# Late layer-0 modulation vectors moved from a Vector/Pool multiply-accumulate to fp32 PE matmuls, with the planner's fp32 matmul cost revised

A Trainium2 kernel in Tile, reviewed for correctness before it was run.

## The reference

~~~python
import math
import jax, jax.numpy as jnp
from jax import lax
import numpy as np
D_MODEL = 1024
BATCH = 1
SEQ = 1024
DEPTH = 2
GRID_W = 64
CTX_LEN = 256
HEAD_DIM = 64
ROPE_THETA = 10000.0
EPS = 1e-6
Q_BLOCK = 128
A_Q_HEADS = 8
A_KV_HEADS = 2
A_WIDTH = A_Q_HEADS * HEAD_DIM
A_KV_WIDTH = A_KV_HEADS * HEAD_DIM
B_WIDTH = D_MODEL // 2
B_WINDOWS = (2, 4, 8, 16)
B_GROUPS = len(B_WINDOWS)
B_GROUP_W = B_WIDTH // B_GROUPS
EVEN_IN = A_WIDTH + 2 * A_KV_WIDTH + B_WIDTH
EVEN_MIX = A_WIDTH + B_WIDTH
C_Q_HEADS = 16
C_KV_HEADS = 4
C_WIDTH = C_Q_HEADS * HEAD_DIM
C_KV_WIDTH = C_KV_HEADS * HEAD_DIM
ODD_IN = C_WIDTH + 2 * C_KV_WIDTH
WINDOW = 128
N_SIDE = WINDOW // Q_BLOCK
BAND_BLOCKS = 2 * N_SIDE + 1
BAND_LEN = BAND_BLOCKS * Q_BLOCK
FFN_HIDDEN = int(math.ceil(8 * D_MODEL / 3 / 256)) * 256
N_EVEN = (DEPTH + 1) // 2
N_ODD = DEPTH // 2
kernel_name = "hybrid_dit_gqa_pool_swa_prefix"
def rmsnorm(x, g):
    xf = x.astype(jnp.float32)
    y = xf * lax.rsqrt(jnp.mean(xf * xf, axis=-1, keepdims=True) + EPS)
    return (y * g.astype(jnp.float32)).astype(x.dtype)
def modulate(x, g, shift, scale):
    return rmsnorm(x, g) * (1 + scale) + shift
def split_heads(t, h):
    return t.reshape(t.shape[0], t.shape[1], h, HEAD_DIM)
def axial_rope(x, rows, cols):
    hd = x.shape[-1]
    quarter = hd // 4
    freqs = ROPE_THETA ** (-jnp.arange(quarter, dtype=jnp.float32) / quarter)
    def rot(a, pos):
        ang = pos.astype(jnp.float32)[:, None] * freqs[None, :]
        cos = jnp.cos(ang)[None, :, None, :]
        sin = jnp.sin(ang)[None, :, None, :]
        a1, a2 = a[..., :quarter], a[..., quarter:]
        return jnp.concatenate([a1 * cos - a2 * sin, a2 * cos + a1 * sin], axis=-1)
    out = jnp.concatenate([rot(x[..., :hd // 2], rows), rot(x[..., hd // 2:], cols)], axis=-1)
    return out.astype(x.dtype)
def dense_gqa_blocks(q, k, v):
    B, S, H, hd = q.shape
    KV = k.shape[2]
    G = H // KV
    nb = S // Q_BLOCK
    scale = 1.0 / math.sqrt(hd)
    qb = q.reshape(B, nb, Q_BLOCK, KV, G, hd).transpose(1, 0, 2, 3, 4, 5)
    def one(qblk):
        s = jnp.einsum('bqkgd,btkd->bkgqt', qblk, k, preferred_element_type=jnp.float32) * scale
        p = jax.nn.softmax(s, axis=-1).astype(v.dtype)
        return jnp.einsum('bkgqt,btkd->bqkgd', p, v)
    o = lax.map(one, qb)
    return o.transpose(1, 0, 2, 3, 4, 5).reshape(B, S, H * hd)
def ctx_attention(q, k, v, sink=None):
    B, T, H, hd = q.shape
    KV = k.shape[2]
    G = H // KV
    scale = 1.0 / math.sqrt(hd)
    qg = q.reshape(B, T, KV, G, hd)
    s = jnp.einsum('bqkgd,btkd->bkgqt', qg, k, preferred_element_type=jnp.float32) * scale
    if sink is not None:
        s_sink = jnp.broadcast_to(sink.reshape(KV, G)[None, :, :, None, None].astype(jnp.float32),
                                  (B, KV, G, T, 1))
        s = jnp.concatenate([s, s_sink], axis=-1)
    p = jax.nn.softmax(s, axis=-1)
    if sink is not None:
        p = p[..., :-1]
    o = jnp.einsum('bkgqt,btkd->bqkgd', p.astype(v.dtype), v)
    return o.reshape(B, T, H * hd)
def window_gqa_blocks(q, k, v, k_ctx, v_ctx, sink):
    B, S, H, hd = q.shape
    KV = k.shape[2]
    G = H // KV
    C = k_ctx.shape[1]
    nb = S // Q_BLOCK
    scale = 1.0 / math.sqrt(hd)
    qb = q.reshape(B, nb, Q_BLOCK, KV, G, hd).transpose(1, 0, 2, 3, 4, 5)
    def band(t):
        tp = jnp.pad(t, ((0, 0), (WINDOW, WINDOW), (0, 0), (0, 0)))
        tp = tp.reshape(B, nb + 2 * N_SIDE, Q_BLOCK, KV, hd)
        tb = jnp.concatenate([tp[:, j:j + nb] for j in range(BAND_BLOCKS)], axis=2)
        return tb.transpose(1, 0, 2, 3, 4)
    kb, vb = band(k), band(v)
    n_i = jnp.arange(nb)[:, None, None]
    q_i = jnp.arange(Q_BLOCK)[None, :, None]
    k_j = jnp.arange(BAND_LEN)[None, None, :]
    qpos = n_i * Q_BLOCK + q_i
    kpos = n_i * Q_BLOCK - WINDOW + k_j
    mask = (kpos >= 0) & (kpos < S) & (jnp.abs(qpos - kpos) <= WINDOW)
    sink_l = sink.reshape(KV, G)[None, :, :, None, None].astype(jnp.float32)
    def one(args):
        qblk, kblk, vblk, m = args
        s_w = jnp.einsum('bqkgd,btkd->bkgqt', qblk, kblk, preferred_element_type=jnp.float32) * scale
        s_w = jnp.where(m[None, None, None], s_w, -jnp.inf)
        s_c = jnp.einsum('bqkgd,btkd->bkgqt', qblk, k_ctx, preferred_element_type=jnp.float32) * scale
        s_s = jnp.broadcast_to(sink_l, (B, KV, G, Q_BLOCK, 1))
        p = jax.nn.softmax(jnp.concatenate([s_w, s_c, s_s], axis=-1), axis=-1).astype(v.dtype)
        o = jnp.einsum('bkgqt,btkd->bqkgd', p[..., :BAND_LEN], vblk)
        o = o + jnp.einsum('bkgqt,btkd->bqkgd', p[..., BAND_LEN:BAND_LEN + C], v_ctx)
        return o
    o = lax.map(one, (qb, kb, vb, mask))
    return o.transpose(1, 0, 2, 3, 4, 5).reshape(B, S, H * hd)
def centred_mean(u, w):
    S = u.shape[1]
    cs = jnp.pad(jnp.cumsum(u.astype(jnp.float32), axis=1), ((0, 0), (1, 0), (0, 0)))
    t = jnp.arange(S)
    lo = jnp.clip(t - w // 2, 0, S)
    hi = jnp.clip(t + w - w // 2, 0, S)
    cnt = (hi - lo).astype(jnp.float32)
    return ((cs[:, hi] - cs[:, lo]) / cnt[None, :, None]).astype(u.dtype)
def pool_mixer(u, w_pool, pool_scale):
    B, S, _ = u.shape
    diffs = []
    for g, w in enumerate(B_WINDOWS):
        ug = u[..., g * B_GROUP_W:(g + 1) * B_GROUP_W]
        diffs.append(centred_mean(ug, w) - ug)
    d = jnp.stack(diffs, axis=2)
    y = jnp.einsum('bsgc,gcd->bsgd', d, w_pool).reshape(B, S, B_WIDTH)
    return y * pool_scale
def even_mixer(h, hc, w_in, w_out, q_gain, k_gain, w_pool, pool_scale, rows, cols, with_ctx):
    def project(t):
        p = t @ w_in
        q, k, v, u = jnp.split(p, [A_WIDTH, A_WIDTH + A_KV_WIDTH, A_WIDTH + 2 * A_KV_WIDTH], axis=-1)
        q = rmsnorm(split_heads(q, A_Q_HEADS), q_gain)
        k = rmsnorm(split_heads(k, A_KV_HEADS), k_gain)
        return q, k, split_heads(v, A_KV_HEADS), u
    q, k, v, u = project(h)
    qc, kc, vc, uc = project(hc)
    q = axial_rope(q, rows, cols)
    k = axial_rope(k, rows, cols)
    a = dense_gqa_blocks(q, jnp.concatenate([k, kc], axis=1), jnp.concatenate([v, vc], axis=1))
    b = pool_mixer(u, w_pool, pool_scale)
    y = jnp.concatenate([a, b], axis=-1) @ w_out
    yc = None
    if with_ctx:
        ac = ctx_attention(qc, kc, vc)
        bc = pool_mixer(uc, w_pool, pool_scale)
        yc = jnp.concatenate([ac, bc], axis=-1) @ w_out
    return y, yc
def odd_mixer(h, hc, w_in, w_out, sink, rows, cols, with_ctx):
    def project(t):
        p = t @ w_in
        q, k, v = jnp.split(p, [C_WIDTH, C_WIDTH + C_KV_WIDTH], axis=-1)
        return split_heads(q, C_Q_HEADS), split_heads(k, C_KV_HEADS), split_heads(v, C_KV_HEADS)
    q, k, v = project(h)
    qc, kc, vc = project(hc)
    q = axial_rope(q, rows, cols)
    k = axial_rope(k, rows, cols)
    y = window_gqa_blocks(q, k, v, kc, vc, sink) @ w_out
    yc = None
    if with_ctx:
        yc = ctx_attention(qc, kc, vc, sink) @ w_out
    return y, yc
def swiglu(h, w_in, w_out):
    g, u = jnp.split(h @ w_in, 2, axis=-1)
    return (jax.nn.silu(g) * u) @ w_out
def setup_inputs(seed: int = 0) -> dict:
    key = jax.random.key(seed)
    ks = jax.random.split(key, 24)
    D = D_MODEL
    def nrm(k, shape, std):
        return jax.random.normal(k, shape, dtype=jnp.float32) * std
    return {
        "x": nrm(ks[0], (BATCH, SEQ, D), 1.0),
        "c": nrm(ks[1], (BATCH, D), 1.0),
        "ctx": nrm(ks[2], (BATCH, CTX_LEN, D), 1.0),
        "c_ctx": nrm(ks[3], (D,), 1.0),
        "w_mod": nrm(ks[4], (DEPTH, D, 6 * D), 0.5 * D ** -0.5),
        "b_mod": nrm(ks[5], (DEPTH, 6 * D), 0.02),
        "g_pre_mix": 1.0 + nrm(ks[6], (DEPTH, D), 0.05),
        "g_post_mix": 1.0 + nrm(ks[7], (DEPTH, D), 0.05),
        "g_pre_ffn": 1.0 + nrm(ks[8], (DEPTH, D), 0.05),
        "g_post_ffn": 1.0 + nrm(ks[9], (DEPTH, D), 0.05),
        "we_in": nrm(ks[10], (N_EVEN, D, EVEN_IN), D ** -0.5),
        "we_out": nrm(ks[11], (N_EVEN, EVEN_MIX, D), EVEN_MIX ** -0.5),
        "we_q_gain": 1.0 + nrm(ks[12], (N_EVEN, HEAD_DIM), 0.05),
        "we_k_gain": 1.0 + nrm(ks[13], (N_EVEN, HEAD_DIM), 0.05),
        "we_pool": nrm(ks[14], (N_EVEN, B_GROUPS, B_GROUP_W, B_GROUP_W), B_GROUP_W ** -0.5),
        "we_pool_scale": 1.0 + nrm(ks[15], (N_EVEN, B_WIDTH), 0.1),
        "wo_in": nrm(ks[16], (N_ODD, D, ODD_IN), D ** -0.5),
        "wo_out": nrm(ks[17], (N_ODD, C_WIDTH, D), C_WIDTH ** -0.5),
        "wo_sink": nrm(ks[18], (N_ODD, C_Q_HEADS), 0.5),
        "w_ffn_in": nrm(ks[19], (DEPTH, D, 2 * FFN_HIDDEN), D ** -0.5),
        "w_ffn_out": nrm(ks[20], (DEPTH, FFN_HIDDEN, D), FFN_HIDDEN ** -0.5),
    }
def reference(x, c, ctx, c_ctx, w_mod, b_mod, g_pre_mix, g_post_mix, g_pre_ffn, g_post_ffn,
              we_in, we_out, we_q_gain, we_k_gain, we_pool, we_pool_scale,
              wo_in, wo_out, wo_sink, w_ffn_in, w_ffn_out):
    S = x.shape[1]
    ROWS = S // GRID_W
    rows = jnp.repeat(jnp.arange(ROWS, dtype=jnp.int32), GRID_W)
    cols = jnp.tile(jnp.arange(GRID_W, dtype=jnp.int32), ROWS)
    silu_c = jax.nn.silu(c)
    silu_cc = jax.nn.silu(c_ctx)
    for l in range(DEPTH):
        with_ctx = l < DEPTH - 1
        mod = (silu_c @ w_mod[l] + b_mod[l])[:, None, :]
        mod_c = (silu_cc @ w_mod[l] + b_mod[l])[None, None, :]
        sh_m, sc_m, gt_m, sh_f, sc_f, gt_f = jnp.split(mod, 6, axis=-1)
        csh_m, csc_m, cgt_m, csh_f, csc_f, cgt_f = jnp.split(mod_c, 6, axis=-1)
        h = modulate(x, g_pre_mix[l], sh_m, sc_m)
        hc = modulate(ctx, g_pre_mix[l], csh_m, csc_m)
        i = l // 2
        if l % 2 == 0:
            y, yc = even_mixer(h, hc, we_in[i], we_out[i], we_q_gain[i], we_k_gain[i],
                               we_pool[i], we_pool_scale[i], rows, cols, with_ctx)
        else:
            y, yc = odd_mixer(h, hc, wo_in[i], wo_out[i], wo_sink[i], rows, cols, with_ctx)
        x = x + gt_m * rmsnorm(y, g_post_mix[l])
        h = modulate(x, g_pre_ffn[l], sh_f, sc_f)
        x = x + gt_f * rmsnorm(swiglu(h, w_ffn_in[l], w_ffn_out[l]), g_post_ffn[l])
        if with_ctx:
            ctx = ctx + cgt_m * rmsnorm(yc, g_post_mix[l])
            hc = modulate(ctx, g_pre_ffn[l], csh_f, csc_f)
            ctx = ctx + cgt_f * rmsnorm(swiglu(hc, w_ffn_in[l], w_ffn_out[l]), g_post_ffn[l])
    return x
_drawn_inputs = setup_inputs
def setup_inputs(seed=0):
    import zlib
    import numpy as np
    out = dict(_drawn_inputs(seed))
    spreads = {}
    factors = {'g_pre_mix': 2.97,
     'g_post_mix': 2.736,
     'g_post_ffn': 2.822,
     'we_q_gain': 8.0,
     'we_k_gain': 8.0,
     'wo_sink': 64.0}
    for name, (base, spread) in spreads.items():
        noise = np.random.default_rng([zlib.crc32(name.encode()), seed]).standard_normal(out[name].shape)
        drawn = base * np.exp(spread * noise) if base else spread * noise
        out[name] = __import__('jax').numpy.asarray(drawn.astype(out[name].dtype))
    for name, factor in factors.items():
        out[name] = (out[name] * factor).astype(out[name].dtype)
    return out
~~~

## The kernel before

This version passed the check below.

Parts that the change does not touch are left out, as marked.

~~~python
from contextlib import ExitStack
import heapq
import numpy as np
import concourse.bass as bass
import concourse.tile as tile
from concourse import mybir
from concourse._compat import with_exitstack
F32 = mybir.dt.float32
F32R = mybir.dt.float32r
AF = mybir.ActivationFunctionType
ALU = mybir.AluOpType
AX = mybir.AxisListType
PSUM = bass.MemoryType.PSUM
DRAM = bass.MemoryType.DRAM
P = 128
D = 1024
KT = D // P
SEQ = 1024
CTX = 256
EPS = 1e-6
NH = 22
GRP = 2
BIG = 1.0e30
WINDOWS = (2, 4, 8, 16)
NQ, NS = 38, 19
AHEADS = (90, 60, 100, 90, 80)
AHEAD_OF = ((100, {'p': 2, 'Q': 2, 'S': 2}), (250, {'p': 0, 'Q': 10, 'S': 2}), (150, {'p': 2, 'Q': 6, 'S': 0}), (100, {'p': 2, 'Q': 10, 'S': 6}), (250, {'p': 1, 'Q': 4, 'S': 0}), (250, {'p': 1, 'Q': 4, 'S': 2}), (250, {'p': 1, 'Q': 4, 'S': 0}), (250, {'p': 1, 'Q': 4, 'S': 2}))
MODLATE = (2, 3, 4)
POOLE = 4
OUTM = ("0", "c")
OUTWP0 = 0
OUTWP = 0
OUTL = False
TAILX = (1, 3, 5, 7)
# ... lines 35 to 41 left out
REST = 1.0
WP7 = 0
SIZES = (2, 4, 4, 4, 4, 4), (2, 4, 4, 4, 4, 4), (4, 4, 4, 4, 6)
EARLY = 2
PSPL = True
POOLC = 2
SHARES = (0.9, 0.95, 0.9, 0.7)
KEPT = (5, 2), (7, 3)
POOLX = (1, 3, 5)
# ... lines 51 to 56 left out
CC = Chunk("cc", 256, 0, False)
class Plan:
    LAT = {
# ... lines 60 to 64 left out
    LAT_DMA = 1500
    SETS = {"Exp": (0,), "Tanh": (0, 18), "Sqrt": (3,), "Silu": (18,)}
    LOAD_WINDOW, WINDOW = 30000.0, 400000.0
# ... lines 68 to 74 left out
    def __init__(self, nc):
        E = self.Engine
        self.engines = [E(self, "PE", nc.tensor), E(self, "ACT", nc.scalar), E(self, "DVE", nc.vector),
                        E(self, "PL", nc.gpsimd), E(self, "SP", nc.sync)]
        self.times = None
        self.ops, self.hist, self.bias, self.phase, self.gate = [], {}, 0, 0, None
        self.tiles, self.tag_bufs = {}, {}
    @staticmethod
# ... lines 83 to 90 left out
    def region(self, a):
# ... lines 92 to 94 left out
        if a.space != DRAM:
            row = 1
            for s in shape[1:]:
                row *= s
            if a.space == PSUM:
                return ((0, P), (0, row))
            p, f = divmod(a.offset, row)
            return ((p, p + dims[0][1]), (f, f + 1 + sum((c - 1) * s for s, c in dims[1:])))
        box, off, step = [], a.offset, 1
# ... lines 104 to 116 left out
    def add(self, eng, op, args, kw):
# ... lines 118 to 120 left out
        if "out" not in kw:
            outs.append(rest.pop(0))
        if op == "tensor_tensor_reduce":
            outs.append(rest.pop())
        ins = [a for a in rest + ins if self.is_ap(a)]
        i = len(self.ops)
        deps, tiles = ({} if self.gate is None else {self.gate: False}), []
        for wr, lst in ((False, ins), (True, outs)):
            for a in lst:
                name = a.tensor.name
                r = self.region(a)
                h = self.hist.setdefault(name, ([], []))
                for w in ((False, True) if wr else (True,)):
                    for j, q in h[w]:
                        if j != i and self.meets(q, r):
                            deps[j] = deps.get(j, False) or w
                    if wr:
                        h[w][:] = [x for x in h[w] if not self.covers(r, x[1])]
                h[wr].append((i, r))
                bufs = getattr(getattr(a.tensor, "tag_meta", None), "bufs", None)
                if bufs is not None and a.space != DRAM and bufs > 1:
                    tag = a.tensor.tag
                    self.tag_bufs[tag] = bufs
                    self.tiles.setdefault(name, [tag, i, i, 0])[2] = i
                    if name not in tiles:
                        tiles.append(name)
        for n in tiles:
            self.tiles[n][3] += 1
        cost, fset = self.cost(eng.name, op, args, kw, outs, ins)
        load = eng.name == "SP" and all(a.space == DRAM for a in ins)
        if eng.name == "DVE":
            port = op != "stream_shuffle" and all(a.space != PSUM for a in ins + outs)
        else:
            port = eng.name == "PL" and op != "memset"
        self.ops.append((eng, op, args, kw, deps, tiles, cost, fset, i + self.bias, load, self.phase, port))
    def cost(self, e, op, args, kw, outs, ins):
        o = outs[0] if "out" in kw or e != "ACT" else args[0]
        if op == "dma_start":
            n = 4 * self.free(o) * list(o.ap)[0][1]
            return max(56.0, n / 360.0), None
        if e == "PE":
            mv = args[2]
            n = self.free(mv)
            if op == "transpose":
                return max(54.0, n / 1.2) + 2.7, None
            return max(104.0, n / 2.4 + 13.0) if mv.dtype == F32R else max(216.0, n / 0.6) + 2.7, None
        n = max(self.free(a) for a in ins + [o]) if ins else self.free(o)
        ps = any(a.space == PSUM for a in ins)
        ptr = any(self.free(a) == 1 for a in ins) and n > 1
        if e == "ACT":
            c = (51.0 if ins[0].space == PSUM else 93.0) + n / 1.2
            c += 93.0 * (self.is_ap(kw.get("bias")) or self.is_ap(kw.get("scale"))) + 93.0 * ("accum_out" in kw)
            return c, self.SETS.get(args[2].name)
        if e == "PL":
            return {"tensor_tensor": 160 + 2.13 * n, "tensor_scalar": 175 + 3.34 * n}.get(op, 40), None
        if op == "reciprocal":
            return 69 + 6.25 * n, None
        if op in ("tensor_copy", "tensor_scalar", "memset"):
            return 69 + 61 * ptr + n * (1.0417 if ps else 0.5208), None
        if op == "tensor_tensor_reduce":
            return 129 + 1.0417 * n, None
        return 69 + 61 * (ptr and op == "scalar_tensor_tensor") + 1.0417 * n, None
    def merge(self, *starts, share=1.0, rest=1.0):
        n = len(self.ops)
        for k, (a, b) in enumerate(zip(starts, starts[1:] + (n,))):
            f = (n - starts[0]) / (b - a) * (rest if k else share)
            for i in range(a, b):
                o = self.ops[i]
                self.ops[i] = o[:8] + (starts[0] + (o[8] - a) * f,) + o[9:]
    def settle(self):
        n = len(self.ops)
        at = [o[8] for o in self.ops]
        for i in range(n - 1, -1, -1):
            for j in self.ops[i][4]:
                at[j] = min(at[j], at[i])
        perm = sorted(range(n), key=lambda i: (at[i], i))
        new = {i: k for k, i in enumerate(perm)}
        ops = [self.ops[i] for i in perm]
        self.ops = [o[:4] + ({new[j]: w for j, w in o[4].items()},) + o[5:8] + (k,) + o[9:] for k, o in enumerate(ops)]
        span = {}
        for k, o in enumerate(self.ops):
            for t in o[5]:
                span.setdefault(t, [k, k])[1] = k
        for t, (a, b) in span.items():
            self.tiles[t][1:3] = a, b
    def layout(self):
        self.settle()
        ops, n = self.ops, len(self.ops)
        names = [e.name for e in self.engines]
        succ, npred = [[] for _ in range(n)], [0] * n
        for i, o in enumerate(ops):
            for j, w in o[4].items():
                succ[j].append((i, w))
# ... lines 214 to 221 left out
        for t, v in prof.items():
            assert v.max() <= self.tag_bufs[t], (t, int(v.max()), self.tag_bufs[t], int(v.argmax()))
        slots = {t: [0.0] * b for t, b in self.tag_bufs.items()}
        left = {k: v[3] for k, v in self.tiles.items()}
# ... lines 226 to 244 left out
        def fits(i):
            for t in ops[i][5]:
                if t not in live:
                    tag, a = self.tiles[t][0], self.tiles[t][1]
                    if not slots[tag]:
                        return tag
                    if a > front and prof[tag][front:a].max() >= self.tag_bufs[tag]:
                        return tag
                    near, res = AHEAD_OF[ops[i][10]]
# ... lines 254 to 259 left out
        while len(order) < n:
            best, early = None, []
            for e in names:
                while True:
# ... lines 264 to 274 left out
                    p, i = av[0]
                    if best is not None and max(free[e], ready[i]) >= best[0]:
                        break
                    tag = fits(i)
                    if tag is not None:
                        heapq.heappop(av)
                        hold[tag].append(i)
                        continue
                    need = max(ready[i], port_free) if ops[i][11] else ready[i]
                    for tl in ops[i][5]:
                        if tl not in live:
                            need = max(need, min(slots[self.tiles[tl][0]]))
                    if need > max(free[e], ready[i]):
                        heapq.heappop(av)
                        ready[i] = need
                        heapq.heappush(f, (need, ops[i][8], i))
                        continue
                    s = max(free[e], ready[i])
                    if best is None or s < best[0]:
                        best = (s, e, i)
# ... lines 295 to 314 left out
            if e == "SP":
                free[e] = s + 525
                t0 = max(s + 1100, dma_free)
                dma_free = t0 + cost
                end = dma_free + self.LAT_DMA
# ... lines 320 to 337 left out
            for tl in tiles:
                tfree[tl] = max(tfree[tl], end + (0 if e == "SP" else 180))
                left[tl] -= 1
                if not left[tl]:
# ... lines 342 to 387 left out
):
    plan = Plan(tc.nc)
    T, S, V, G, SP = plan.engines
    cst = ctx.enter_context(tc.tile_pool(name="cst", bufs=1))
    sb = ctx.enter_context(tc.tile_pool(name="sb", bufs=1))
    ps_p = ctx.enter_context(tc.tile_pool(name="ps", bufs=1, space=PSUM))
    dr = ctx.enter_context(tc.tile_pool(name="dr", bufs=1, space=DRAM))
# ... lines 395 to 398 left out
    def qt_(shape, dt, s="q"):
        return sb.tile(shape, dt, tag="Q", name=nm("Q_" + s), bufs=NQ)
    def st(shape, dt, s="s"):
        return sb.tile(shape, dt, tag="S", name=nm("S_" + s), bufs=NS)
    def small(shape, dt, s="t"):
        return sb.tile(shape, dt, tag="T", name=nm(s), bufs=24)
    def pst(n=512, dt=F32):
        t = ps_p.tile([P, 512], dt, tag="ps", name=nm("ps"), bufs=8)
        return t[:, :n]
    class Feat:
# ... lines 409 to 413 left out
        def part(self, i):
            if self.parts[i] is None:
                self.parts[i] = qt_([P, self.kp, self.ch.n], self.dt, self.s)
            return self.parts[i]
        def k(self, k):
            return self.part(k // self.kp)[:, k % self.kp, :]
    class Quad:
        def __init__(self, s):
            self.parts = [qt_([P, 2, 512], F32R, s) for _ in range(2)]
        def k(self, k):
            return self.parts[k // 2][:, k % 2, :]
# ... lines 425 to 429 left out
    ident = cst.tile([P, P], F32, name="ident")
    ones = cst.tile([P, P], F32, name="ones")
    selg = cst.tile([P, 5, 10], F32, name="selg")
    selb = cst.tile([P, 5, P], F32R, name="selb")
    band = cst.tile([P, 384], F32, name="band")
    edge = cst.tile([P, 4, 16], F32, name="edge")
    epsc = cst.tile([P, 1], F32, name="epsc")
    c2 = cst.tile([P, KT, 2], F32, name="c2")
    bm = cst.tile([P, 2, 6, KT], F32, name="bm")
    gn = cst.tile([P, 4, 2, KT], F32, name="gn")
    qkg = cst.tile([P, 2], F32, name="qkg")
    psc = cst.tile([P, 4], F32, name="psc")
    snk = cst.tile([P, 8, 4], F32, name="snk")
    mod = cst.tile([P, 2, 6, 2, KT], F32, name="mod")
    fin = cst.tile([P, 2, 4, 2, KT], F32, name="fin")
    ones2 = ones[:, 0:2]
    x_scr = {ch: dr.tile([P, KT, ch.n], F32, name="x_scr_" + ch.name) for ch in (L0, L1, CC)}
    m_scr = {ch: dr.tile([P, KT, 2, ch.n], F32, name="m_scr_" + ch.name) for ch in (L0, L1, CC)}
    q_scr = {ch: dr.tile([8, 2, P, ch.n], F32, name="q_scr_" + ch.name) for ch in (L0, L1, CC)}
    g_scr = [dr.tile([P, NH, 2, 512], F32, name=f"g_scr_{l}") for l in range(2)]
    gc_scr = dr.tile([P, NH, CTX], F32, name="gc_scr")
    a_scr = [{ch: dr.tile([P, NH, 2, ch.n], F32, name=f"a_scr_{l}_" + ch.name) for ch in (L0, L1, CC)[:3 - l]} for l in range(2)]
    f_scr = [dr.tile([P, KT, 512], F32, name=f"f_scr_{l}") for l in range(2)]
    def split(hi, lo, src, pool=False):
        S.activation(hi, src, AF.Copy)
        (G if pool else V).tensor_tensor(lo, src, r32(hi), op=ALU.subtract)
    def load_x(src, ch, tok=0):
# ... lines 457 to 465 left out
    def rstd(xf):
# ... lines 467 to 469 left out
        for k in range(0, KT, kk):
# ... lines 471 to 476 left out
            else:
                V.tensor_tensor(accs[i], accs[i], sq, op=ALU.add)
        acc, other = accs
        V.tensor_tensor(acc, acc, other, op=ALU.add)
        acc = acc[:, 0, :]
        if kk > 1:
            V.tensor_tensor(acc, acc, accs[0][:, 1, :], op=ALU.add)
        ps = pst(2 * nt)
        for t in range(nt):
            T.matmul(ps[:, 2 * t:2 * t + 2], acc[:, t * P:(t + 1) * P], ones2, start=True, stop=True)
        r = small([P, 4], F32, "rs")[:, :nt]
        S.activation(r, ps[:, 0:2 * nt:2], AF.Sqrt, bias=epsc, scale=1.0 / D)
        V.reciprocal(r, r)
        rb = st([P, 4, P], F32, "rb")[:, :nt, :]
        V.tensor_copy(rb, r.unsqueeze(2).to_broadcast([P, nt, P]))
        pr = pst(n)
        for t in range(nt):
            T.transpose(pr[:, t * P:(t + 1) * P], rb[:, t, :], ident)
        return pr
    def prenorm(xf, l, kind, r=None, into=None, keep=None):
# ... lines 497 to 500 left out
        a = fin[:, l, 2 * kind, ch.ci, :]
        b = mod[:, l, 3 * kind, ch.ci, :]
        xk = xf
        for k in range(KT):
# ... lines 505 to 510 left out
    def prenorm_pair(xf, r, x0, l, kind):
        a = fin[:, l, 2 * kind, 0, :]
        b = mod[:, l, 3 * kind, 0, :]
        db = small([P, 4], F32, "db")
        V.tensor_tensor(db, b[:, 4:8], b[:, 0:4], op=ALU.subtract)
# ... lines 516 to 527 left out
            V.scalar_tensor_tensor(t4, hi0, bk, t2, op0=ALU.add, op1=ALU.subtract)
            for i, f in ((1, t2), (2, t3), (0, t1), (3, t4)):
                split(t[i][0].k(k), t[i][1].k(k), f)
            S.activation(t[4][0].k(k), hi1, AF.Identity, bias=bk, scale=1.0)
            V.scalar_tensor_tensor(t[4][1].k(k), hi1, bk, r32(t[4][0].k(k)), op0=ALU.add, op1=ALU.subtract)
        return t
    def postnorm(yf, xsrc, l, kind):
        xf = load_x(*xsrc)
        r = rstd(yf)
        a = fin[:, l, 2 * kind + 1, yf.ch.ci, :]
        for k in range(KT):
            V.scalar_tensor_tensor(yf.k(k), yf.k(k), a[:, k:k + 1], r, op0=ALU.mult, op1=ALU.mult)
            (G if k in POOLX else V).tensor_tensor(xf.k(k), xf.k(k), yf.k(k), op=ALU.add)
        return xf
    def chain(yf, xsrc, xdst, l, kind, nxt, into=None, keep=None):
        xf = postnorm(yf, xsrc, l, kind)
        if xdst is not None:
            store_x(xf, *xdst)
        return prenorm(xf, *nxt, into=into, keep=keep) if nxt is not None else None
    def chain_halves(ch, src, dst, dtok, l, kind, nxt):
        full = (Feat(ch, F32R, "hh"), Feat(ch, F32R, "hl")) if nxt else None
        def run(yf, j):
            into = halves(ch, full, j) if nxt else None
            chain(halves(ch, (yf,), j)[0], (src, half(ch, j), j * 256), (dst, dtok + j * 256), l, kind, nxt, into)
        return full, run
    def mod_row(l, v0, nv):
        for b in range(2):
            acc = [pst() for _ in range(nv)]
            for k in range(KT):
                for v in range(nv):
                    w = st([P, 512], F32, "wm")
                    o = (v0 + v) * D + b * 512
                    SP.dma_start(out=w, in_=w_mod[l, k * P:(k + 1) * P, o:o + 512])
                    T.matmul(acc[v][0:2, :], c2[:, k, :], w, start=(k == 0), stop=(k == KT - 1))
            tp = pst()
            for v in range(nv):
                row = st([P, 512], F32, "row")
                S.activation(row[0:2, :], acc[v][0:2, :], AF.Copy)
                for j in range(4):
                    i = v * 4 + j
                    T.transpose(tp[:, 2 * i:2 * i + 2], row[0:2, j * P:(j + 1) * P], ident[0:2, 0:2])
            tv = tp[:, 0:nv * 8].rearrange("p (v k c) -> p v c k", v=nv, c=2)
            for v in range(nv):
                for c in range(2):
                    V.tensor_tensor(mod[:, l, v0 + v, c, b * 4:b * 4 + 4], tv[:, v, c, :], bm[:, l, v0 + v, b * 4:b * 4 + 4], op=ALU.add)
    def mod_vec(l, v, cs, pool=0):
        for half in range(2):
            acc = [st([P, 512], F32, "ma") for _ in cs]
            for k in range(KT):
                w = sb.tile([P, 512], F32, tag="MW", name=nm("mw"), bufs=3)
                o = v * D + half * 512
                SP.dma_start(out=w, in_=w_mod[l, k * P:(k + 1) * P, o:o + 512])
                for a, c in zip(acc, cs):
                    if (k + 2 * c) % 4 < pool:
                        t = a if k == 0 else st([P, 512], F32, "mp")
                        S.activation(t, w, AF.Copy, scale=c2[:, k, c:c + 1])
                        if k:
                            G.tensor_tensor(a, a, t, op=ALU.add)
                    elif k == 0:
                        V.tensor_scalar(a, w, c2[:, k, c:c + 1], None, op0=ALU.mult)
                    else:
                        V.scalar_tensor_tensor(a, w, c2[:, k, c:c + 1], a, op0=ALU.mult, op1=ALU.add)
            for a, c in zip(acc, cs):
                tp = pst()
                for j in range(4):
                    T.transpose(tp[:, j * P:(j + 1) * P], a[:, j * P:(j + 1) * P], ident)
                col = small([P, 4], F32, "mc")
                V.reduce_sum(col, tp.rearrange("p (j i) -> p j i", j=4), axis=AX.X)
                V.tensor_tensor(mod[:, l, v, c, half * 4:half * 4 + 4], col, bm[:, l, v, half * 4:half * 4 + 4], op=ALU.add)
    def fin_pre(l, kind, cs=(0, 1)):
        for c in cs:
            V.scalar_tensor_tensor(fin[:, l, 2 * kind, c, :], mod[:, l, 3 * kind + 1, c, :], 1.0, gn[:, 2 * kind, l, :], op0=ALU.add, op1=ALU.mult)
    def fin_post(l, kind, cs=(0, 1)):
        for c in cs:
            V.tensor_tensor(fin[:, l, 2 * kind + 1, c, :], mod[:, l, 3 * kind + 2, c, :], gn[:, 2 * kind + 1, l, :], op=ALU.mult)
    wpool = [0]
    def wunit(src):
        raw = qt_([P, 1024], F32, "raw")
        SP.dma_start(out=raw, in_=src)
        wh, wl = qt_([P, 1024], F32R, "wh"), qt_([P, 1024], F32R, "wl")
        S.activation(wh, raw, AF.Copy)
        c = D - wpool[0]
        if c:
            V.tensor_tensor(wl[:, :c], raw[:, :c], r32(wh[:, :c]), op=ALU.subtract)
        if c < D:
            G.tensor_tensor(wl[:, c:], raw[:, c:], r32(wh[:, c:]), op=ALU.subtract)
        return wh, wl
    def lin(w, h, ps, c=slice(None)):
        hi, lo = h
        kt = [slice(k * P, (k + 1) * P) for k in range(KT)]
        for k in range(KT):
# ... lines 619 to 626 left out
    def outproj(src, mixes):
        ys = [Feat(m[0].ch, F32, "y") for m in mixes]
        for m in range(KT):
            w = wunit(src[m])
            for mx, y in zip(mixes, ys):
                ps = pst(mx[0].ch.n)
                lin(w, mx, ps)
                S.activation(y.k(m), ps, AF.Copy)
        return ys
    def product(ps, wh, wl, t, first, last):
# ... lines 637 to 641 left out
    class Upper:
        def __init__(self, f):
            self.f = f
        def k(self, k):
            return self.f.k(k + 4)
    def ffn_gates(l, h, units, ws=None, per=2, hc=None):
        fs = h, tuple(Upper(f) for f in h)
        for i in range(0, len(units), per):
            us = units[i:i + per]
            w = [ws[u] if ws else wunit(w_ffn_in[l, u, 0]) for u in us]
            ps = [pst() for _ in us]
            for j in range(2):
                c = slice(j * 512, j * 512 + 512)
                for k, u in enumerate(us):
                    product(ps[k], w[k][0][:, c], w[k][1][:, c], fs[j], j == 0, j == 1)
                    gs = st([P, 512], F32, "gs")
                    S.activation(gs, ps[k], AF.Copy)
                    SP.dma_start(out=g_scr[l][:, u, j, :], in_=gs)
            if hc:
                for k, u in enumerate(us):
                    pc = pst(CTX)
                    lin(w[k], hc, pc)
                    gc = st([P, 512], F32, "gs")[:, 0:CTX]
                    S.activation(gc, pc, AF.Copy)
                    SP.dma_start(out=gc_scr[:, u, :], in_=gc)
    def ffn_pair(l, t, first, hc=None):
        t1, t2, t3, t4, b22 = t
        late = None
        for u in range(NH):
            if u == NH - EARLY:
                ws = [wunit(w_ffn_out[l, i]) for i in range(first)]
            ga, up = (qt_([P, 1024], F32, "raw") for _ in range(2))
            SP.dma_start(out=ga, in_=w_ffn_in[l, u, 0])
            SP.dma_start(out=up, in_=w_ffn_in[l, u, 1])
            gs = qt_([P, 2, 512], F32, "gs")
            SP.dma_start(out=gs, in_=g_scr[l][:, u, :, :])
            p1, p2 = (qt_([P, 2, 512], F32, "sw") for _ in range(2))
            V.tensor_tensor(p1[:, 0, :], up[:, 0:512], up[:, 512:1024], op=ALU.add)
            V.tensor_tensor(p1[:, 1, :], p1[:, 0, :], ga[:, 0:512], op=ALU.subtract)
            V.tensor_tensor(p2[:, 0, :], ga[:, 0:512], up[:, 0:512], op=ALU.subtract)
            V.tensor_tensor(p2[:, 1, :], ga[:, 512:1024], p1[:, 1, :], op=ALU.subtract)
            s12, s34 = [(qt_([P, 2, 512], F32R, "wh"), qt_([P, 2, 512], F32R, "wl")) for _ in range(2)]
            a22 = st([P, 512], F32R, "wh"), st([P, 512], F32R, "wl")
            split(*s12, p1)
            split(*s34, p2)
            split(*a22, up[:, 512:1024])
            def prod(ps, w, i, f, first, last):
                product(ps, w[0][:, i, :], w[1][:, i, :], f, first, last)
            p6, p5, p7, p4 = (pst() for _ in range(4))
            v2, v3, uu, cu, cg = (st([P, 512], F32, "v") for _ in range(5))
            prod(p6, s12, 1, t2, True, True)
# ... lines 693 to 699 left out
            def late(u=u, gs=gs, s34=s34, p5=p5, v2=v2, uu=uu, cu=cu, cg=cg, prod=prod):
                prod(p5, s34, 1, b22, False, True)
                V.tensor_tensor(cg, v2, p5, op=ALU.add)
                for ch, g, v in ((L0, gs[:, 1, :], uu), (L1, cg, cu)):
# ... lines 704 to 706 left out
                    split(hi, lo, v)
                    for j, o in enumerate((hi, lo)):
                        SP.dma_start(out=a_scr[l][ch][:, u, j, :], in_=r32(o))
            product(p4, a22[0], a22[1], t4, True, True)
            V.tensor_tensor(uu, v3, p4, op=ALU.add)
            if hc:
# ... lines 713 to 715 left out
                SP.dma_start(out=gc, in_=gc_scr[:, u, :])
                pu = pst(CTX)
                product(pu, a21[0], a21[1], hc, True, False)
                product(pu, a22[0], a22[1], tuple(Upper(f) for f in hc), False, True)
# ... lines 720 to 724 left out
        late()
        return ws
    def ffn_out(l, chs, sizes, ws0=None, last=None):
        ys = {ch: Feat(ch, F32, "yf") for ch in chs}
        groups = [range(sum(sizes[:i]), sum(sizes[:i + 1])) for i in range(len(sizes))]
        for units in groups:
            nu = len(units)
            acts = {}
            for ch in chs:
                acts[ch] = [], []
                per = 1024 // ch.n
                for j in range(2):
                    for i in range(0, nu, per):
                        m = min(per, nu - i)
                        t = qt_([P, m, ch.n], F32R, "ac")
                        SP.dma_start(out=r32(t), in_=a_scr[l][ch][:, units[i]:units[i] + m, j, :])
                        acts[ch][j].extend(t[:, k, :] for k in range(m))
            ws = ws0 if ws0 and units is groups[0] else [wunit(w_ffn_out[l, u]) for u in units]
            def rows(ch, ms, c=slice(None)):
                for m in ms:
                    o = ys[ch].k(m)[:, c]
                    ps = pst(o.shape[1])
                    for i in range(nu):
                        wh, wl = (w[:, m * P:(m + 1) * P] for w in ws[i])
# ... lines 749 to 762 left out
        return ys
    def pair_up(l, y, xsrc, xdst, gate, h0, kept, held, hc=None):
        wpool[0] = D
        ws = {u: wunit(w_ffn_in[l, u, 0]) for u in range(NH - kept, NH)}
# ... lines 767 to 777 left out
    SHUF = [(i + 16) % 32 for i in range(32)]
# ... lines 779 to 873 left out
    def attend(kv, ch, pair, cq, banks, bands, dst, ahead, sinkp=None):
# ... lines 875 to 968 left out
        S.activation(sw[0:64, :, :], pvps[64:128, 0, :, :], AF.Copy)
        S.activation(sw[64:128, :, :], pvps[0:64, 1, :, :], AF.Copy)
        V.tensor_tensor(sw[0:64, :, :], sw[0:64, :, :], pvps[0:64, 0, :, :], op=ALU.add)
        V.tensor_tensor(sw[64:128, :, :], sw[64:128, :, :], pvps[64:128, 1, :, :], op=ALU.add)
# ... lines 973 to 980 left out
    def load_mix(ch, part=None):
# ... lines 982 to 984 left out
        for i in range(KT // hi.kp):
            for j, f in enumerate((hi, lo)):
                SP.dma_start(out=r32(f.part(i)), in_=m_scr[ch][:, i * f.kp:(i + 1) * f.kp, j, tok:tok + own.n])
        return hi, lo
# ... lines 989 to 996 left out
    def poolmix(ch, g, u, wp, dst):
        w = WINDOWS[g]
        n = ch.n
        end = SEQ if ch.latent else CTX
        bufs = [qt_([P, 1024], F32, "pm") for _ in range(2)]
        t0, t1 = ch.tok - w // 2, ch.tok + n + w // 2 - 1
        a, b = max(t0, 0), min(t1, end)
        cur, width = bufs[1][:, 0:t1 - t0], 1
        if a > t0:
            G.memset(cur[:, 0:a - t0], 0.0)
        if b < t1:
            G.memset(cur[:, b - t0:t1 - t0], 0.0)
        S.activation(cur[:, a - t0:b - t0], u[:, a:b], AF.Copy)
        i = 0
        while width < w:
# ... lines 1012 to 1022 left out
        split(dh, dl, d, PSPL)
        ps = pst(n)
        T.matmul(ps, wp[:, 0, g, :], dh, start=True, stop=False)
        T.matmul(ps, wp[:, 0, g, :], dl, start=False, stop=False)
# ... lines 1027 to 1033 left out
        if not isinstance(dst, tuple):
            for j, t in enumerate((hi, lo)):
                SP.dma_start(out=dst[:, 4 + g, j, :], in_=r32(t))
    SP.dma_start(out=c2, in_=cvec)
    V.memset(epsc, EPS)
    S.activation(c2, c2, AF.Silu)
    plan.bias = 60
    SP.dma_start(out=ones, in_=ones_in)
    SP.dma_start(out=ident, in_=ident_in)
    SP.dma_start(out=bm, in_=b_mod)
    SP.dma_start(out=gn, in_=gains)
    plan.bias = 0
# ... lines 1046 to 1060 left out
    sb2 = selb.rearrange("p m q -> p (m q)")
    S.activation(sb2[:, 0:512], sraw[0], AF.Copy)
    S.activation(sb2[:, 512:640], sraw[1], AF.Copy)
    SP.dma_start(out=edge, in_=edge_in)
    SP.dma_start(out=psc, in_=pool_scale)
# ... lines 1066 to 1068 left out
    def proj0(chs, ms):
# ... lines 1070 to 1076 left out
        for m in ms:
            w = wunit(we_in[m])
            for ch in chs:
                n = ch.n
                ps = pst(n)
                lin(w, h[ch], ps)
                if m == 1:
                    kv.put_v(ch, 0, ps)
                elif m >= 6:
                    g = m - 6
                    if ch.latent:
                        if ut[g] is None:
                            ut[g] = qt_([P, SEQ], F32, "u")
                        u = ut[g][:, ch.tok:ch.tok + n]
                    else:
                        if ucc[0] is None:
                            ucc[0] = qt_([P, 4, CTX], F32, "uc")
                        u = ucc[0][:, g, :]
                    S.activation(u, ps, AF.Copy)
                else:
                    sq = st([P, 512], F32, "hq")[:, :n]
                    S.activation(sq, ps, AF.Square)
                    S.activation(raw[ch][m], ps, AF.Copy)
                    sqs[ch][m] = sq
                    if m == heads[-1]:
                        ss = pst(n)
                        for i in heads:
                            T.matmul(ss[0:10, :], selg[:, max(i - 1, 0), :], sqs[ch][i], start=(i == heads[0]), stop=(i == m))
                        head_norm(ch, raw[ch], ss, cs, kv)
    a = len(plan.ops)
    proj0((L0, CC), (0, 2, 3, 4, 5))
    m = len(plan.ops)
    for v in (2, 3, 4):
        if v not in MODLATE:
            mod_vec(0, v, (0, 1), POOLE)
    if len(plan.ops) > m:
        plan.merge(a, m)
    h[L1] = prenorm(load_x(*x_in(L1)), 0, 0)
    proj0((L1,), (0, 1))
    proj0((L0, CC), (1, 6, 7, 8, 9))
    h = {L1: h[L1]}
    wpr = st([P, 4, P], F32, "wpr")
    SP.dma_start(out=wpr, in_=we_pool)
    wp = qt_([P, 2, 4, P], F32R, "wp")
    split(wp[:, 0, :, :], wp[:, 1, :, :], wpr)
    plan.phase = 1
    wpool[0] = WP0
    a = len(plan.ops)
    if OUTM[0][0] == 'c':
        attend0(kv, CC, m_scr[CC], AHEADS[0])
    attend0(kv, L0, m_scr[L0], AHEADS[0])
    if OUTM[0][0] != 'c':
        attend0(kv, CC, m_scr[CC], AHEADS[0])
    b = len(plan.ops)
    for g in range(4):
        poolmix(CC, g, ucc[0][:, g, :], wp, m_scr[CC])
    for g in range(4):
        proj0((L1,), (6 + g,))
        for ch in (L0, L1):
            poolmix(ch, g, ut[g], wp, m_scr[ch])
        ut[g] = None
    proj0((L1,), (2, 3, 4, 5))
    h = None
    c = len(plan.ops)
    for v in MODLATE:
        mod_vec(0, v, (0, 1), POOLC)
    fin_post(0, 0)
    fin_pre(0, 1)
    plan.merge(a, b, c, share=SHARES[0])
    h0 = Feat(L0, F32R, "hh"), Feat(L0, F32R, "hl")
    def rest(c, ys):
        for y in ys:
            if y.ch.name == "cc":
                res[0] = chain(y, x_in(CC), (x_scr[CC],), 0, 0, (0, 1))
            else:
                t = y.ch.tok
                chain(y, (x, y.ch, t), (x_scr[L0], t), 0, 0, (0, 1), tuple(Half(y.ch, f, slice(t, t + y.ch.n)) for f in h0), (f_scr[0], t))
    res = [None]
    mixes = {"0": (L0, None), "a": (L0, 0), "b": (L0, 1), "c": (CC, None)}
    for c in OUTM:
        rest(c, outproj(we_out, [load_mix(*mixes[i]) for i in c]))
        wpool[0] = OUTWP0
    hc, = res
    plan.phase = 2
    wpool[0] = WP1
    a = len(plan.ops)
    attend0(kv, L1, m_scr[L1], AHEADS[1])
    m = len(plan.ops)
    mod_vec(0, 5, (0, 1))
    fin_post(0, 1)
    b = len(plan.ops)
    ffn_gates(0, h0, range(NH - KEPT[0][0]), hc=hc)
    plan.merge(a, m, b, share=SHARES[1])
    gate = len(plan.ops)
    y, = outproj(we_out, [load_mix(L1)])
    tt = pair_up(0, y, x_in(L1), x_scr[L1], gate, h0, *KEPT[0], hc)
    h0 = None
    plan.phase = 7
    wpool[0] = WP5
    a = len(plan.ops)
    ws = ffn_pair(0, tt, SIZES[0][0], hc)
    hc = tt = None
    wpool[0] = WP6
    ys = ffn_out(0, (L0, CC), SIZES[0], ws)
    b = len(plan.ops)
    for v in (0, 1):
        mod_vec(1, v, (0, 1))
    fin_pre(1, 0)
    for v in (2, 3, 4, 5):
        mod_vec(1, v, (0,))
    fin_post(1, 0, (0,))
    fin_pre(1, 1, (0,))
# ... lines 1189 to 1196 left out
    def proj1(chs, ms):
        cs = load_rope(chs[0])
        for m in ms:
            w = wunit(wo_in[m])
            for ch in chs:
                if m >= 4 and not ch.latent:
                    continue
                n = ch.n
                ps = pst(n)
                lin(w, h[ch], ps)
                if m in (2, 3):
                    kv.put_v(ch, m - 2, ps)
                    continue
                t = st([P, 512], F32, "kn")[:, :n]
                S.activation(t, ps, AF.Copy, scale=0.125 if m >= 4 else 1.0)
                if ch.latent:
                    rotary(t, cs)
# ... lines 1214 to 1217 left out
    def attend1(ch, cq, dst, ahead, pairs=range(8)):
        for p in pairs:
# ... lines 1220 to 1222 left out
            for t in (i, i + 1):
                j0, j1 = max(0, t - 1), min(8, t + 2)
                bands.append((j0, j1, (j0 - (t - 1)) * P))
            attend(kv, ch, p, cq, banks, bands, dst, ahead, p)
# ... lines 1227 to 1271 left out
    plan.merge(a, b, share=SHARES[3])
    gate = len(plan.ops)
    y, = outproj(wo_out, [mix])
    mix = None
    tt = pair_up(1, y, (x_scr[L1], L1), x_scr[L1], gate, h0, *KEPT[1])
    h0 = None
    plan.phase = 5
    wpool[0] = WP5
    ws = ffn_pair(1, tt, SIZES[2][0])
    plan.phase = 6
    def last(ys, rows):
# ... lines 1283 to 1290 left out
        plan.merge(a, b, share=0.6)
    ffn_out(1, (L0, L1), SIZES[2], ws, last)
    plan.emit()
def _layout(inputs):
# ... lines 1295 to 1304 left out
    a["cvec"] = np.stack([f["c"][0].reshape(KT, P).T, f["c_ctx"].reshape(KT, P).T], axis=-1)
    a["w_mod"] = f["w_mod"]
    a["b_mod"] = pk(f["b_mod"].reshape(2, 6, D))
    a["gains"] = pk(np.stack([f["g_pre_mix"], f["g_post_mix"], f["g_pre_ffn"], f["g_post_ffn"]]))
# ... lines 1309 to 1311 left out
    a["qk_gain"] = np.stack([np.tile(f["we_q_gain"][0], 2), np.tile(f["we_k_gain"][0], 2)], axis=-1)
# ... lines 1313 to 1326 left out
    a["rope"] = np.stack([np.tile(cos, (2, 1)), np.tile(sin, (2, 1))], axis=1).astype(np.float32)
# ... lines 1328 to 1347 left out
_INS = ["x", "ctxt", "cvec", "w_mod", "b_mod", "gains", "we_in", "we_out", "qk_gain", "we_pool", "pool_scale",
        "wo_in", "wo_out", "sink", "w_ffn_in", "w_ffn_out", "rope", "ident_in", "ones_in", "selg_in", "selb_in", "band_in", "edge_in"]
def kernel(**inputs):
# ... lines 1351 to 1357 left out
    for name in _INS:
        a = lay[name]
        arrays[f"in_{name}"] = a
        args.append(nc.dram_tensor(f"in_{name}", a.shape, _mybir.dt.from_np(a.dtype), kind="ExternalInput").ap())
    args.append(nc.dram_tensor("out_0_dram", (P, KT, SEQ), _mybir.dt.float32, kind="ExternalOutput").ap())
# ... lines 1363 to 1368 left out
~~~

## The change

The three layer-0 modulation vectors in `MODLATE` are needed only after the first attention. They were computed by long chains of scalar multiply-accumulates on ACT, DVE and Pool. The new `mod_mm` loads the weights in 512 KiB pairs, multiplies both conditioning columns at once on the tensor engine, transposes the two result rows back to feature-on-partition layout and adds the bias. A planner gate keeps each matmul group behind its last weight load, so the PSUM bank opens only when the data is near. The fp32 matmul cost is lowered so that the list scheduler places these operations realistically.

~~~diff
--- before.py
+++ after.py
@@ -162,9 +162,9 @@
             mv = args[2]
             n = self.free(mv)
             if op == "transpose":
                 return max(54.0, n / 1.2) + 2.7, None
-            return max(104.0, n / 2.4 + 13.0) if mv.dtype == F32R else max(216.0, n / 0.6) + 2.7, None
+            return max(104.0, n / 2.4 + 13.0) if mv.dtype == F32R else max(104.0, n / 1.2) + 2.7, None
         n = max(self.free(a) for a in ins + [o]) if ins else self.free(o)
         ps = any(a.space == PSUM for a in ins)
         ptr = any(self.free(a) == 1 for a in ins) and n > 1
         if e == "ACT":
@@ -569,8 +569,29 @@
             tv = tp[:, 0:nv * 8].rearrange("p (v k c) -> p v c k", v=nv, c=2)
             for v in range(nv):
                 for c in range(2):
                     V.tensor_tensor(mod[:, l, v0 + v, c, b * 4:b * 4 + 4], tv[:, v, c, :], bm[:, l, v0 + v, b * 4:b * 4 + 4], op=ALU.add)
+    def mod_mm(l, v):
+        for b in range(2):
+            ws = []
+            for k in range(0, KT, 2):
+                w = qt_([P, 2, 512], F32, "wm")
+                o = v * D + b * 512
+                SP.dma_start(out=w, in_=w_mod[l, k * P:(k + 2) * P, o:o + 512].rearrange("(a p) n -> p a n", p=P))
+                ws += [w[:, 0, :], w[:, 1, :]]
+            plan.gate = len(plan.ops) - 1
+            acc = pst()
+            for k, w in enumerate(ws):
+                T.matmul(acc[0:2, :], c2[:, k, :], w, start=(k == 0), stop=(k == KT - 1))
+            plan.gate = None
+            row = st([P, 512], F32, "row")
+            S.activation(row[0:2, :], acc[0:2, :], AF.Copy)
+            tp = pst()
+            for j in range(4):
+                T.transpose(tp[:, 2 * j:2 * j + 2], row[0:2, j * P:(j + 1) * P], ident[0:2, 0:2])
+            tv = tp[:, 0:8].rearrange("p (k c) -> p c k", c=2)
+            for c in range(2):
+                V.tensor_tensor(mod[:, l, v, c, b * 4:b * 4 + 4], tv[:, c, :], bm[:, l, v, b * 4:b * 4 + 4], op=ALU.add)
     def mod_vec(l, v, cs, pool=0):
         for half in range(2):
             acc = [st([P, 512], F32, "ma") for _ in cs]
             for k in range(KT):
@@ -1138,9 +1159,9 @@
     proj0((L1,), (2, 3, 4, 5))
     h = None
     c = len(plan.ops)
     for v in MODLATE:
-        mod_vec(0, v, (0, 1), POOLC)
+        mod_mm(0, v)
     fin_post(0, 0)
     fin_pre(0, 1)
     plan.merge(a, b, c, share=SHARES[0])
     h0 = Feat(L0, F32R, "hh"), Feat(L0, F32R, "hl")
~~~

## The check

The check is the build for the chip, then a run in the instruction-level simulator with its race detector on. The run must end, and the outputs must be finite and agree with the reference within bounds. The ways it can end:

A. it passes
B. a data race: two accesses to the same memory (SBUF, PSUM or DRAM) that nothing orders, a PSUM bank conflict among them
C. a semaphore race: a wait that different increments can meet, or an increment or clear that is not ordered with a wait and can change what the wait sees
D. deadlock or hang: instructions wait on each other for ever, whether the build finds the cycle, the simulator stops, or the run times out
E. NaN or inf turns up in an output or on the way
F. wrong values: finite, but they differ from the reference by more than the check allows
G. a read of memory that was never written or still holds another tile's data, or an access out of bounds
H. the build refuses the kernel: no space, an operand or instruction that the hardware rules do not allow, or a check of the builder such as low-precision accumulation
I. the chip stops the program with an error

## The review, before the run

**Weight layout.** `cvec` is reshaped `(KT, P).T`, so `c2[p, k, :]` holds feature `k*128+p`. The load `w_mod[l, k * P:(k + 2) * P, o:o + 512].rearrange("(a p) n -> p a n", p=P)` puts row `(k+a)*128+p` at `w[p, a, :]`. `ws +=` appends both halves in order, so index k in the matmul loop meets its own block. The DMA has 128 partitions, two runs and a contiguous last dimension of 512, and the destination is a `[P, 2, 512]` tile. Safe.

**Matmul.** The output `acc[0:2, :]` has 512 fp32 columns, exactly one bank. `start` is on k=0 and `stop` on k=7, and the group owns its bank, so other PE work between its matmuls cannot clear its bits. `selg` already runs the same form, a narrow fp32 stationary with 512 fp32 moving columns. Safe.

**Return path.** Only `row[0:2, :]` is written, and only `row[0:2, ...]` is transposed. Four transposes fill `tp[:, 0:8]` completely, and `tv[:, c, :]` picks columns 2j+c. The target `mod[:, l, v, c, b * 4:b * 4 + 4]` matches what `mod_vec` wrote. No unwritten bytes are read.

**Consumers.** v = 2, 3 and 4 are all still produced. `fin_post(0, 0)` needs v=2, `fin_pre(0, 1)` needs v=4, and the later norm bias needs v=3. `fin` follows through access history on `mod`.

**Ordering.** Tile generates the semaphores. The planner only chooses an order from recorded dependencies.
- `plan.gate = len(plan.ops) - 1` names the last weight DMA. It adds one backward edge per matmul and is reset to `None` before the ACT copy.
- A backward edge cannot form a cycle, and `settle` remaps it with the rest.
- Per half there are 4 loads, 8 matmuls, 1 copy, 4 transposes and 2 adds. Six halves make 114 operations, plus 4 from `fin`.

**Cost change.** Halving the fp32 matmul estimate reorders work throughout the kernel, but it feeds only time estimates. The slot assertion works on the settled order, which does not use cost. Slots are taken and returned per tile, so a different timing should not oversubscribe them.

**Numerics.** Full fp32 operands with fp32 accumulation over 1024 terms replace DVE/Pool fp32 sums. Only rounding order changes, and these vectors do not enter the layer-0 query/key scores.

**Slots: the place of least trust.** `assert v.max() <= self.tag_bufs[t]` turns any excess into a build failure.
- **Q (38).** The old path used MW and S; the new one holds four Q tiles from load to last matmul. Phase 1 also holds the `h[L1]` high/low parts (about 8), four `ut`, `ucc`, `wp`, two `pm` buffers, a weight unit (3) and whatever K/V and attention tiles live in Q. The baseline must stay at or below 34. `AHEAD_OF` reserves 10 Q in phase 1, which hints at room but does not prove it.
- **PSUM (8).** `acc` ends at the ACT copy before `tp` begins, so the stream still adds one bank. That bank is now held for roughly 15 of 19 stream positions instead of about a quarter of them. An attention peak that earlier missed the short `tp` spans could now coincide. Phase 2 runs the same `attend0` beside two open `ffn_gates` banks plus a modulation transpose bank, so one extra bank in phase 1 is plausible. `SHARES[0] = 0.9` also ends attention before the tail of the other streams.
- **S.** `row` is one tile against two `ma` plus `mp`. Pressure falls.
- **SBUF.** There is no new tag, and the Q tile keeps its 4 KiB size.

The omitted DRAM branch of `region` must accept two pattern dimensions inside one tensor dimension. `w_mod` is never written, so even an imprecise box yields no dependency.

The arithmetic, layouts and synchronisation close. The remaining risk is the slot profile, whose baseline depends on code not shown.

A 0.70, B 0.02, C 0.01, D 0.05, E 0.01, F 0.04, G 0.02, H 0.14, I 0.01.

Forecast: A.

## The result

The version passed the check. It also gave the right result on a Trainium2 chip.

## Which parts matter

Each of these was run through the same check:

- the change without its part at lines 166 to 166 (from `return max(104.0, n / 2.4 + 13.0) if mv.dtype == F32R else max(216.0, `) of the kernel before: passed the check
- the change without its part at lines 1142 to 1142 (from `mod_vec(0, v, (0, 1), POOLC)`) of the kernel before: passed the check

## Why

**The two parts stand alone.** With the old cost line kept and `mod_mm` in use, the check passed. With the new cost line and `mod_vec(0, v, (0, 1), POOLC)` kept, it passed too. As far as this check shows, neither part hides a fault of the other.

**Feature order.** `c2[:, k, :]` holds features k·128+p. The load's `"(a p) n -> p a n"` puts row (k+a)·128+p into `w[p, a, :]`, and `ws += [w[:, 0, :], w[:, 1, :]]` keeps the halves in k order. Writing `(p a)` would pair all but two of each load's 256 weight rows with another feature: finite, wrong values.

**Accumulation.** `pst()` allocates a full `[P, 512]` fp32 tile, one bank, so `acc` shares its bank with no other open group. `start=(k == 0)` opens it and the seven matmuls after that add. The Trainium skill's PSUM page says a first matmul clears the written bits of the whole bank in the quadrants it writes. A second group placed in `acc`'s bank while it was open could therefore have dropped partial sums. `tp` is a tile of its own, and its transposes accumulate nothing.

**Partial tiles.** ACT writes only `row[0:2, :]`, and the transposes read only `row[0:2, j * P:(j + 1) * P]` with `ident[0:2, 0:2]`. Passing all 128 rows would have read unwritten bytes. The four transposes fill columns 0 to 7 of `tp`, exactly what `tp[:, 0:8]` reads. Column 2j+c becomes `tv[:, c, j]`; swapping the k and c factors in the rearrange would have mixed the two conditionings.

**The gate.** `plan.gate = len(plan.ops) - 1` names the fourth load. `add` starts each matmul's `deps` with that index, always smaller than its own. For k=6 and 7, which read that load's tile, `deps.get(j, False) or w` raises the entry to True, so the data edge is not weakened. Without the `- 1`, the first matmul would carry its own index, and the history test `j != i` does not remove such an entry. That operation would wait on itself. `merge` changes only sort keys and `settle` remaps the indices, so the edges survive both.

**Consumers.** v = 2, 3 and 4 are still written to the same `mod` slices. `fin_post(0, 0)` and `fin_pre(0, 1)` follow in the same stream, and `add` finds the overlap through `hist`.

**The cost line.** `cost` feeds the layout's times. `merge` and `settle` order by `o[8]` and dependencies, without cost. A new estimate can therefore change the emitted order, but it removes no recorded edge. The run with only this part passed, so the program laid out with the new estimate satisfied the build and the race detector.

**Slots.** Four Q tiles per half are added while the `ma` and `mp` S tiles go away. The assertion `v.max() <= self.tag_bufs[t]` held in every version run. The peak counts for Q and PSUM are not printed, so the remaining margin is unknown. The passes also do not show that the new order is faster, nor that other settings of `SHARES` or `NQ` would fit (not run).

## On a chip

A simulator pass leaves open how the chip's fp32 matmul rounds. Here the version also gave the right result on a Trainium2 chip, as the result states. Stale written bits from an earlier kernel are covered by `start=(k == 0)`, by the Trainium skill's PSUM page.

## The review in hindsight

The forecast was right. What decided it was tracing the weight rows to `c2`, giving `acc` a bank of its own, and seeing that the gate index always points backward and that `settle` remaps it.

One step was thin. "Slots are taken and returned per tile, so a different timing should not oversubscribe them" answers oversubscription, but not whether the list scheduler could get stuck. `fits` can refuse an operation, which the loop then puts in `hold[tag]`, and a cost change can alter which tiles go live first. The 0.05 for a deadlock was given without naming that path. The passes of the full change and of the run with only the cost line close it for those two versions.

"It adds one backward edge per matmul" is also slightly loose: for k=6 and 7 the gate coincides with an existing data dependency. The point to check was that the entry ends as True, and `deps.get(j, False) or w` shows it. The doubt about Q and PSUM peaks was fair, since the shown code does not give the baseline.

## What to carry to other kernels

When an accumulation moves from Vector code to matmuls, check that the load's row order matches the stationary slice for every k, that the open group has its bank to itself, and that partly written tiles are read only where written. In a kernel that schedules itself, check that a hand-added dependency names an earlier operation, does not weaken a data edge, and is cleared afterwards. For a changed cost estimate, separate what uses cost from what uses only recorded dependencies, then run each part of the change alone, as was done here.
